# A change to a kernel

A Trainium2 kernel in Tile. Each change is traced through the code before it is run; then its result is given, and at the end why.

## The inputs

From the reference program:

~~~python
D_MODEL = 1024
BATCH = 1
SEQ = 512
DEPTH = 2
BLOCK = 128
A_WIDTH = D_MODEL // 2
A_HEAD_DIM = 64
A_HEADS = A_WIDTH // A_HEAD_DIM
A_KV_HEADS = A_HEADS // 4
WINDOW = 128
B_WIDTH = D_MODEL - A_WIDTH
SSM_GROUP = 16
SSM_GROUPS = B_WIDTH // SSM_GROUP
SSM_STATE = 64
DT_MIN = 0.001
DT_MAX = 0.1
C_WIDTH = D_MODEL
C_HEADS = A_HEADS
C_HEAD_DIM = C_WIDTH // C_HEADS
C_KV_HEADS = C_HEADS // 4
IDX_HEADS = 8
IDX_DIM = 64
TOPK_MAX = 256
NUM_BUCKETS = 32
REL_MAX_DIST = 1024
EPS = 1e-6
NEG_INF = -1e30
EVEN_SPLITS = (A_WIDTH, A_KV_HEADS * A_HEAD_DIM, A_KV_HEADS * A_HEAD_DIM, A_WIDTH, B_WIDTH, B_WIDTH)
ODD_SPLITS = (C_WIDTH, C_KV_HEADS * C_HEAD_DIM, C_KV_HEADS * C_HEAD_DIM, C_WIDTH,
              IDX_HEADS * IDX_DIM, IDX_DIM, IDX_HEADS)
N_EVEN = (DEPTH + 1) // 2
N_ODD = DEPTH // 2
HEAD_DIM = 64
N_HEADS_TOTAL = D_MODEL // HEAD_DIM
N_MEM_HEADS = 4
N_MIX_HEADS = N_HEADS_TOTAL - N_MEM_HEADS
D_MIX = N_MIX_HEADS * HEAD_DIM
MEM_TOKENS = 256
D_FF = 2816
def setup_inputs(seed=0):
    out = dict(first_inputs(seed))
    for name, value in second_inputs(seed + 1).items():
        if name != "x":
            out[name + "_2"] = value
    return out
def setup_inputs(seed=0):
    import zlib
    import numpy as np
    out = dict(_drawn_inputs(seed))
    spreads = {}
    factors = {'norm_g': 3.103,
     'ev_q_norm_g': 8.0,
     'ev_k_norm_g': 8.0,
     'ev_sinks': 4.864,
     'ev_ssm_log_dt': 3.827,
     'ev_ssm_a_re': 200.0,
     'ev_ssm_a_im': 3.757,
     'ev_ssm_b_re': 4.757,
     'ev_ssm_b_im': 4.728,
     'ev_ssm_c_re': 4.676,
     'ev_ssm_c_im': 4.864,
     'ev_glu_b': 8.0,
     'od_q_norm_g': 8.0,
     'od_k_norm_g': 8.0,
     'norm_mem_2': 4.65,
     'conv_b_2': 18.815,
     'norm_ffn_2': 3.645,
     'b_forget_2': 54.024}
    for name, (base, spread) in spreads.items():
        noise = np.random.default_rng([zlib.crc32(name.encode()), seed]).standard_normal(out[name].shape)
        drawn = base * np.exp(spread * noise) if base else spread * noise
        out[name] = __import__('jax').numpy.asarray(drawn.astype(out[name].dtype))
    for name, factor in factors.items():
        out[name] = (out[name] * factor).astype(out[name].dtype)
    return out
~~~

## The kernel

This version passes the check below. Parts that the changes do not touch are left out, as marked.

~~~python
import math
from contextlib import ExitStack, nullcontext
import numpy as np
import concourse.bass as bass
import concourse.tile as tile
from concourse import mybir
F32 = mybir.dt.float32
F32R = mybir.dt.float32r
BF = mybir.dt.bfloat16
AF = mybir.ActivationFunctionType
OP = mybir.AluOpType
AX = mybir.AxisListType
PSUM = bass.MemoryType.PSUM
DRAM = bass.MemoryType.DRAM
S, D, NB = 512, 1024, 4
DFF, NFT = 2816, 22
NEAR = 8
EPS = 1e-6
BIG = 1e30
WSZ = 2080
def t5_buckets():
    b = np.arange(640)
    starts = list(range(16)) + T5_LARGE
    out = np.zeros(640, np.int64)
    for i, s in enumerate(starts):
        out[b >= s] = i
    return out
# ... lines 28 to 78 left out
def build(tc, t, out, dbg=None, upto=99):
    nc = tc.nc
    ctx = ExitStack()
    dbg = dbg or {}
    with ctx:
        _build(tc, nc, ctx, t, out, dbg, upto)
def _build(tc, nc, ctx, t, out, dbg, upto):
    V, A, G, PE = nc.vector, nc.scalar, nc.gpsimd, nc.tensor
    def pool(stack, name, bufs=1, **kw):
        return stack.enter_context(tc.tile_pool(name=name, bufs=bufs, **kw))
    def phase(stack, name, bufs=1, **kw):
        return pool(stack, name, bufs, reuse_waits="tile", **kw)
    cst = pool(ctx, "cst")
    rawp = pool(ctx, "rawp", 2)
    wp = pool(ctx, "wp", 2)
    nrm = pool(ctx, "nrm", 1)
# ... lines 95 to 98 left out
    def psum_phase(**tags):
        if banks:
            banks["st"].close()
        banks.clear()
        banks["st"] = ExitStack()
        assert sum(n_ * (2 if nm_ == "spp" else 1) for nm_, n_ in tags.items()) <= 8
        for nm_, n_ in tags.items():
            banks[nm_] = phase(banks["st"], "p_" + nm_, n_, space=PSUM)
    def pst(tag):
        return banks[tag].tile([128, 512], F32, tag=tag, name=tag)
    def acc():
        return pst("acc")
    def sps():
        return pst("sps")
    def spp():
        return banks["spp"].tile([128, 1024], F32, tag="spp", name="spp").rearrange("p (i k) -> p i k", i=2)
    def tps():
        return pst("tps")
    psum_phase(acc=2, ft=1, tps=2, sps=2, yp=1)
    ctx.callback(lambda: banks["st"].close())
    def dump(name, ap):
        if name in dbg:
            nc.sync.dma_start(dbg[name], ap.bitcast(F32) if ap.dtype == F32R else ap)
    ident = cst.tile([128, 128], F32, name="ident")
    A.dma_start(ident, t["ident"])
    identb = cst.tile([128, 128], BF, name="identb")
    swam = cst.tile([128, 256], BF, name="swam")
    mhalf = cst.tile([128, 16], F32, name="mhalf")
    V.memset(mhalf, -0.5)
    V.tensor_copy(identb, ident)
    def bcast_row(ap1d, n):
        return bass.AP(tensor=ap1d.tensor, offset=ap1d.offset, ap=[[0, 128], [1, n]])
    bias_d = drp.tile([8, 128, 640], F32, name="bias_d")
    bias_1 = drp.tile([8, 640], F32, name="bias_1")
    def bias_tables(pl, ps2):
        oh = pl.tile([32, 640], F32, name="oh", bufs=1)
        A.dma_start(oh, t["onehot"])
        rel = pl.tile([32, 8], F32, name="rel", bufs=1)
        A.dma_start(rel, t["rel_bias"])
        brow = pl.tile([8, 640], F32, name="brow", bufs=1)
        for ps, (c0, c1) in zip(ps2, ((0, 512), (512, 640))):
            PE.matmul(ps[:8, :c1 - c0], rel, oh[:, c0:c1], start=True, stop=True)
            A.activation(brow[:, c0:c1], ps[:8, :c1 - c0], AF.Copy, scale=-1.0)
        G.dma_start(bias_1, brow)
        G.dma_start(swam, t["swamask"])
    def bias_spread(ins):
        with tc.issue_after(ins):
            G.dma_start(bias_d.rearrange("h p x -> p h x"),
                        bass.AP(tensor=bias_1.tensor, offset=bias_1.offset, ap=[[0, 128], [640, 8], [1, 640]]))
    evq = [0, False]
    def urgent():
        return tc.high_priority()
    ring = {"n": 0, "extra": None, "lo": V}
    def ring_start(extra):
        ring["n"], ring["extra"] = 2, extra
    def slab(src, r0, kc, pieces, wpool=None, parts=None, lo_after=None):
        n = sum(p[1] for p in pieces)
        per = max(1, 1024 // n)
        pl = wpool
        if pl is None:
            ring["n"] += 1
            pl = ring["extra"] if ring["extra"] and ring["n"] % 3 == 0 else wp
        hi = pl.tile([128, WSZ], F32R, tag="wh", name="wh")[:, :kc * n].rearrange("p (k n) -> p k n", n=n)
        lo = pl.tile([128, WSZ], F32R, tag="wl", name="wl")[:, :kc * n].rearrange("p (k n) -> p k n", n=n)
        def part(k0, k1):
            raw = rawp.tile([128, 1024], F32, tag="raw", name="raw")[:, :(k1 - k0) * n].rearrange(
# ... lines 165 to 170 left out
            eng = G if ring["lo"] is G and k0 > 0 else V
            with urgent() if evq[1] else nullcontext():
                A.activation(hi[:, k0:k1], raw, AF.Copy)
                with tc.issue_after(lo_after()) if lo_after else nullcontext():
                    eng.tensor_tensor(lo[:, k0:k1], raw, hi[:, k0:k1].bitcast(F32), op=OP.subtract)
        for k0 in range(0, kc, per):
            f = lambda k0=k0: part(k0, min(kc, k0 + per))
            if parts is None:
                f()
            else:
                parts.append(f)
        return hi, lo
    def mm3(ps, lh, ll, rh, rl, first, last, pe=PE):
        pe.matmul(ps, lh, rh, start=first, stop=False)
        pe.matmul(ps, lh, rl, start=False, stop=False)
        pe.matmul(ps, ll, rh, start=False, stop=last)
    def fm(ps, w, c0, m, x, kc=8, pe=PE):
        wh, wl = w
        for k in range(kc):
            xh, xl = x(k)
            mm3(ps, wh[:, k, c0:c0 + m], wl[:, k, c0:c0 + m], xh, xl, k == 0, k == kc - 1, pe)
    def tm(ps, w, x, kc=8, pe=PE):
        wh, wl = w
        for k in range(kc):
            xh, xl = x(k)
            mm3(ps, xh, xl, wh[:, k], wl[:, k], k == 0, k == kc - 1, pe)
    class Xt:
        pass
    def rstd_of(ss, n, div):
        r = sml.tile([128, 16], F32, tag="rstd", name="rstd", bufs=4)
        V.tensor_scalar(r[:, :n], ss, 1.0 / div, EPS, op0=OP.mult, op1=OP.add)
        r2 = sml.tile([128, 16], F32, tag="rstd2", name="rstd2", bufs=4)
        G.tensor_tensor(r2[:, :n], r[:, :n], mhalf[:, :n], op=OP.pow)
        return r2[:, :n]
    def norm_scale(hb, gb, xn, prev=None):
        ss = sml.tile([128, 4], F32, tag="ss", name="ss", bufs=4)
        hv = [slice(0, 512), slice(512, 1024)]
        for i in range(2):
            A.activation(xn[:, hv[i]], hb[:, hv[i]], AF.Square, accum_out=ss[:, i:i + 1])
        with tc.issue_after(prev) if prev is not None else nullcontext():
            V.tensor_scalar(ss[:, 2:3], ss[:, 0:1], 1.0 / D, EPS, op0=OP.mult, op1=OP.add)
        V.scalar_tensor_tensor(ss[:, 3:4], ss[:, 1:2], 1.0 / D, ss[:, 2:3], op0=OP.mult, op1=OP.add)
        r = sml.tile([128, 1], F32, tag="rs1", name="rs1", bufs=4)
        G.tensor_tensor(r, ss[:, 3:4], mhalf[:, :1], op=OP.pow)
        for i in range(2):
            last = V.scalar_tensor_tensor(xn[:, hv[i]], hb[:, hv[i]], r, gb[:, hv[i]], op0=OP.mult, op1=OP.mult)
        return last.ins
    def load_gain(gap, eng=A):
        gb = nrm.tile([128, 1024], F32, tag="gb", name="gb")
        eng.dma_start(gb, bcast_row(gap, 1024))
        return gb
    def new_x():
        x = Xt()
        x.h = [xp.tile([128, 4, 512], F32R, tag="x", name="xh") for _ in range(2)]
        x.l = [xp.tile([128, 4, 512], F32R, tag="x", name="xl") for _ in range(2)]
        return x
    turned = [None]
    def to_x(xn, hdst, ldst, nk=8, tags=("tps", "tps"), view=lambda a: a):
        for half in range(nk // 4):
            ps = pst(tags[half])
            pv = ps.rearrange("p (k t) -> p k t", k=4)
            for k in range(4):
                turned[0] = PE.transpose(pv[:, k], xn[:, (half * 4 + k) * 128:(half * 4 + k + 1) * 128], ident).ins
            pv = view(pv)
            h_ = hdst(half)
            A.activation(h_, pv, AF.Copy)
            V.tensor_tensor(ldst(half), pv, h_.bitcast(F32), op=OP.subtract)
    def norm_block(hb, gb, x, tb, tags=("tps", "tps"), pl=None, put_off=None):
        xn = (pl or nrm).tile([128, 1024], F32, tag="xn", name="xn")
        norm_scale(hb, gb, xn)
        sl = slice(tb * 128, (tb + 1) * 128)
        def rest():
            to_x(xn, lambda hf: x.h[hf][:, :, sl], lambda hf: x.l[hf][:, :, sl], tags=tags)
        if put_off:
            put_off(rest)
        else:
            rest()
    def xk(x, c0=0, c1=512):
        return lambda k: (x.h[k // 4][:, k % 4, c0:c1], x.l[k // 4][:, k % 4, c0:c1])
    h = None
    def out_proj(ws, cat, tb, tags):
        for half in range(2):
            ps = pst(tags[half])
            for q in range(2):
                tm(ps[:, q * 256:(q + 1) * 256], ws[half * 2 + q], cat)
            hv = h[:, tb, half * 512:(half + 1) * 512]
            V.tensor_tensor(hv, ps, hv, op=OP.add)
    def wout_slabs(src, ph):
        return [slab(src, 0, 8, [(c * 256, 256)], wpool=wp if c < 2 else ph) for c in range(4)]
    def wpools(st_):
        ring["extra"] = None
        ring["lo"] = V
        return phase(st_, "wo", 2)
    class Steps:
        def __init__(self):
            self.q = []
        def later(self, n, f):
            self.q.append([n, f])
        def tick(self):
            for e in self.q:
                e[0] -= 1
            due = [e for e in self.q if e[0] <= 0]
            self.q = [e for e in self.q if e[0] > 0]
            for e in due:
                e[1]()
        def drain(self):
            while self.q:
                self.tick()
    class Chain:
        def __init__(self):
            self.last = None
        def put(self, op, *a, **k):
            if self.last is None:
                self.last = op(*a, **k).ins
            else:
                with tc.issue_after(self.last):
                    self.last = op(*a, **k).ins
        def matmul(self, *a, **k):
            self.put(PE.matmul, *a, **k)
        def transpose(self, *a, **k):
            self.put(PE.transpose, *a, **k)
    pend = []
    def flush():
        while pend:
            pend.pop(0)()
    def evac(dst, src):
        evq[0] += 1
        if evq[0] % 3 == 0 and not evq[1]:
            V.tensor_copy(dst, src)
        else:
            A.activation(dst, src, AF.Copy)
    def by_i(ap):
        return ap.rearrange("p (j i) -> p i j", i=4)
    def norm_block1(hb, gb, x, tb, pl, prev):
        xn = pl.tile([128, 1024], F32, tag="xn", name="xn")
        last = norm_scale(hb, gb, xn, prev)
        def dst(a):
            return a.rearrange("p k (i t j) -> p t k i j", i=4, t=NB)[:, tb]
        to_x(xn, lambda hf: dst(x.h[hf]), lambda hf: dst(x.l[hf]),
             view=lambda pv: pv.rearrange("p k (j i) -> p k i j", i=4))
        return last
    def xhalf(x, half):
        return lambda k: tuple(a[k // 4][:, k % 4].rearrange("p (i j) -> p i j", i=4)[:, :, half * 64:half * 64 + 64]
                               for a in (x.h, x.l))
    st1 = ExitStack()
# ... lines 316 to 321 left out
    xin = [n0.tile([128, 1024], F32, name=f"xin{tb}", bufs=1) for tb in range(NB)]
    def load_x(tb):
        nc.sync.dma_start(xin[tb], xf[tb * 128:(tb + 1) * 128, :])
    gb = load_gain(t["norm_g"][0])
    for tb in range(NB):
        load_x(tb)
# ... lines 328 to 333 left out
    prm = pp.tile([16, 3, 128], F32, name="prm")
    for i, nm in enumerate(("ev_ssm_a_re", "ev_ssm_a_im")):
        A.dma_start(prm[:, i].rearrange("g (q p) -> g q p", q=2), t[nm][0].rearrange("(q g) p -> g q p", q=2))
    ldt = pp.tile([16, 2], F32, name="ldt")
    A.dma_start(ldt, t["ev_ssm_log_dt"][0].rearrange("(q g) -> g q", q=2))
    qT = l1.tile([128, 4, 512], F32, name="qT")
    kT = l1.tile([128, 2, 512], F32, name="kT")
    vt = l1.tile([128, 4, 128], F32, name="vt")
    def head_norm(src, nh, dh, dsts):
        with urgent():
            sq = pj.tile([128, 256], F32, tag="sq", name="sq", bufs=1)
            A.activation(sq[:, :nh * dh], src, AF.Square)
            ss = sml.tile([128, 4], F32, tag="ssh", name="ssh")
            V.tensor_reduce(ss[:, :nh], sq[:, :nh * dh].rearrange("p (h d) -> p h d", d=dh), axis=AX.X, op=OP.add)
            r = rstd_of(ss[:, :nh], nh, dh)
            for dst in dsts:
                V.tensor_tensor(dst, src.rearrange("p (h d) -> p h d", d=dh),
                                r.rearrange("p (h o) -> p h o", o=1).to_broadcast([128, nh, dh]), op=OP.mult)
    kvparts = []
    w = slab(w_in1, 0, 8, [(512, 256)], parts=kvparts, lo_after=lambda: normed[1])
    normed = []
    keep = {}
    def keep_warm(n):
        if not keep:
            keep["z"] = pp.tile([128, 640], BF, name="zeros")
            G.memset(keep["z"], 0.0)
            keep["ps"] = pst("yp")
        for _ in range(n):
            PE.matmul(keep["ps"], keep["z"][:, :128], keep["z"][:, 128:], start=True, stop=True)
    keep_warm(20)
    def norm_half(half):
        for tb in (2 * half, 2 * half + 1):
            normed.append(norm_block1(xin[tb], gb, x1, tb, n0, normed[-1] if normed else None))
            if half == 0:
                with tc.issue_after(turned[0]):
                    keep_warm(4)
    c1 = Chain()
    def kv_half(half):
        kvf, kn = [], {}
        for part in range(2):
            ps = acc()
            fm(ps[:, :256].rearrange("p (i j) -> p i j", i=4), w, part * 128, 128, xhalf(x1, half), pe=c1 if half else PE)
            f_ = pj.tile([128, 256], F32, tag="qn", name="kvf", bufs=2)
            evac(by_i(f_), ps[:, :256].rearrange("p (i j) -> p i j", i=4))
            kvf.append(f_)
        pe = c1 if half else PE
        def norm(q):
            ps = sps()
            for part in range(2):
                pe.transpose(ps[:, part * 128:(part + 1) * 128], kvf[part][:, q * 128:(q + 1) * 128], ident)
            kn2 = pj.tile([128, 2, 2, 64], F32, tag="kn2", name="kn2", bufs=2)
            head_norm(ps[:, :128], 2, 64, [kn2[:, :, r] for r in range(2)])
            evac(vt[:, 2 * half + q], ps[:, 128:256])
            kn[q] = kn2
        def turn(q):
            sl = slice((2 * half + q) * 128, (2 * half + q + 1) * 128)
            tp = pst("ft")
            for i in range(2):
                pe.transpose(tp[:, i * 128:(i + 1) * 128], kn[q][:, i].rearrange("p a d -> p (a d)"), ident)
            A.activation(kT[:, :, sl], tp[:, :256].rearrange("p (a t) -> p a t", a=2), AF.Copy, scale=qgs[:, 1:2])
        return [lambda: norm(0), lambda: norm(1), lambda: turn(0), lambda: turn(1)]
    norm_half(0)
    for f in kvparts:
        f()
    tmp = nrm.tile([128, 1024], F32, tag="xn", name="tmp")
# ... lines 399 to 404 left out
    for i, nm in enumerate(("ev_ssm_c_re", "ev_ssm_c_im")):
        for hf in range(2):
            nc.sync.dma_start(crow[:, i, hf].rearrange("r (q p) -> r q p", q=2),
                              t[nm][0].rearrange("(q f g) o p -> f (g o) q p", q=2, f=2)[hf])
    mkd = pp.tile([128, 16], F32, name="mkd")
    nc.sync.dma_start(mkd, t["maskd"])
    qg = cst.tile([128, 4], F32, name="qg")
# ... lines 412 to 416 left out
    qgs = cst.tile([128, 4], F32, name="qgs")
# ... lines 418 to 420 left out
    def ctile():
        return tab.tile([128, 512], F32, tag="ctmp", name="ctmp", bufs=2)
    with tc.issue_after(normed[1]):
        V.tensor_copy(prm[:, 2].rearrange("g (q p) -> g q p", q=2),
                      ldt.rearrange("g (q o) -> g q o", o=1).to_broadcast([16, 2, 64]))
    prmps = sps()
    with tc.issue_after(turned[0]):
        for i in range(3):
            PE.transpose(prmps[:, i * 16:(i + 1) * 16], prm[:, i], ident[:16, :16])
    pt = pp.tile([128, 3, 16], F32, name="pt")
    V.tensor_copy(pt, prmps[:, :48].rearrange("p (a b) -> p a b", a=3))
# ... lines 432 to 434 left out
    are, aim = pt[:, 0], pt[:, 1]
    sc = tab.tile([128, 24, 16], F32, name="sc")
    dt_, z, mag, m8, ang, kk, rr, sn, cs, sh2, den, fr, fi, nre, t1, t2 = [sc[:, i] for i in range(16)]
    A.activation(dt_, pt[:, 2], AF.Exp)
    V.tensor_tensor(z, are, dt_, op=OP.mult)
# ... lines 440 to 442 left out
    MAGIC = 12582912.0
# ... lines 444 to 456 left out
    pw = tab.tile([128, 2, 16, 9], F32, name="pw")
# ... lines 458 to 461 left out
    def cmul_pow(dst, src, w, u):
        ng = min(16, 256 // w)
        for a in range(0, 16, ng):
            gg = slice(a, a + ng)
            ta = ctile()[:, :2 * ng * w].rearrange("p (r g w) -> p r g w", r=2, w=w)
            tb_ = ctile()[:, :2 * ng * w].rearrange("p (r g w) -> p r g w", r=2, w=w)
            def ub(i):
                return u[:, i, gg].rearrange("p (o g q) -> p o g q", o=1, q=1).to_broadcast([128, 2, ng, w])
            V.tensor_tensor(ta, src[:, :, gg], ub(0), op=OP.mult)
            V.tensor_tensor(tb_, src[:, :, gg], ub(1), op=OP.mult)
            V.tensor_tensor(dst[:, 0, gg], ta[:, 0], tb_[:, 1], op=OP.subtract)
            V.tensor_tensor(dst[:, 1, gg], ta[:, 1], tb_[:, 0], op=OP.add)
    uu = tab.tile([128, 2, 16], F32, name="uu")
# ... lines 475 to 479 left out
    V.tensor_tensor(t1, are, are, op=OP.mult)
# ... lines 481 to 483 left out
    V.tensor_tensor(t1, nre, are, op=OP.mult)
# ... lines 485 to 487 left out
    V.tensor_tensor(t1, nim, are, op=OP.mult)
# ... lines 489 to 491 left out
    bb = tab.tile([128, 2, 16, 16], F32, name="bb")
    def fb(f):
        return f.rearrange("p (g o) -> p g o", o=1).to_broadcast([128, 16, 16])
# ... lines 495 to 501 left out
    for i in range(2):
        for hf in range(2):
            PE.transpose(cpv[:, i, hf], crow[:, i, hf], ident)
    cc = tab.tile([128, 2, 16, 16], F32, name="cc")
    A.activation(cc.rearrange("p r g o -> p (r g o)"), cps, AF.Copy)
    cbd = tab.tile([128, 2, 4, 2, 16], F32, name="cbd")
    V.memset(cbd, 0.0)
    pb = tab.tile([128, 2, 16, 8], F32, name="pb")
# ... lines 510 to 521 left out
    def bias_read(dst, h0, nh, m0, n):
        G.dma_start(dst, bass.AP(tensor=bias_d.tensor, offset=bias_d.offset + h0 * 128 * 640 + 127 + m0,
                                 ap=[[639, 128], [128 * 640, nh], [1, n]]))
    dm = sp_.tile([128, 32, 16], F32, name="dm")
# ... lines 526 to 528 left out
    u2 = sp_.tile([128, 32, 4, 16], F32, name="u2")
    for cs_ in range(2):
        w = slab(w_in1, 0, 8, [(1280 + cs_ * 256, 256)])
        for i in range(4):
            ps = acc()
            tm(ps[:, :256], w, xk(x1, i * 128, i * 128 + 128), pe=c1)
            if kv_rest:
                kv_rest.pop(0)()
            evac(u2[:, cs_ * 16:(cs_ + 1) * 16, i, :], ps[:, :256].rearrange("p (g x) -> p g x", x=16))
    dump("u2", u2)
    shm = nrm.tile([128, 1024], F32, tag="gb", name="shm").rearrange("p (t c) -> p t c", t=8)
    nc.sync.dma_start(shm, t["shift"])
    yh = ytp.tile([128, 4, 512], F32R, name="yh")
    yl = ytp.tile([128, 4, 512], F32R, name="yl")
    cst_ = {}
    def core_a(qu):
        g0 = qu * 4
        gs = slice(g0, g0 + 4)
        zb = sp_.tile([128, 2, 4, 8, 16], F32, tag="zb", name="zb")
        def tt():
            return ctile().rearrange("p (g s i) -> p g s i", g=4, s=8)
        def pbb(i):
            return pb[:, i, gs].rearrange("p g (s o) -> p g s o", o=1).to_broadcast([128, 4, 8, 16])
        def bbb(i):
            return bb[:, i, gs].rearrange("p g (o i) -> p g o i", o=1).to_broadcast([128, 4, 8, 16])
# ... lines 554 to 558 left out
        cp = sp_.tile([128, 2, 4, 8, 16], F32, tag="cp", name="cp", bufs=2)
        def pwb(i):
            return pw[:, i, gs, 1:9].rearrange("p g (s o) -> p g s o", o=1).to_broadcast([128, 4, 8, 16])
        def ccb(i):
            return cc[:, i, gs].rearrange("p g (o i) -> p g o i", o=1).to_broadcast([128, 4, 8, 16])
        for i in range(2):
            gt = nrm.tile([128, 1024], F32, tag="xn", name="gt").rearrange("p (a g s i) -> p a g s i", a=2, g=4, s=8)
# ... lines 566 to 578 left out
        bt = sp_.tile([128, 2, 4, 128], F32, tag="bt", name="bt")
# ... lines 580 to 589 left out
        c7 = sp_.tile([128, 128], F32, tag="c7", name="c7")
# ... lines 591 to 593 left out
        k0 = sp_.tile([128, 8, 8, 16], F32, tag="k0", name="k0", bufs=2)
# ... lines 595 to 600 left out
        uq = sp_.tile([128, 8, 64], F32, tag="uq", name="uq", bufs=2)
# ... lines 602 to 616 left out
    def core_b(qu):
        gs, cp, k0, uq, buv = cst_[qu]
        def eb(i):
            return et[:, i, gs, :64].rearrange("p (o g) c -> p o g c", o=1).to_broadcast([128, 2, 4, 64])
        def rt():
            return ctile().rearrange("p (r g c) -> p r g c", r=2, g=4)
# ... lines 623 to 625 left out
        zz = sp_.tile([128, 2, 4, 64], F32, tag="zz", name="zz")
        V.tensor_tensor(zz[:, 0], ta[:, 0], tb_[:, 1], op=OP.add)
        V.tensor_tensor(zz[:, 1], ta[:, 1], tb_[:, 0], op=OP.subtract)
        mt = sp_.tile([128, 4, 64], F32, tag="mt", name="mt")
# ... lines 630 to 654 left out
        if qu % 2 == 0:
            cst_["gy"] = sp_.tile([128, 8, 2, 64], F32, tag="gy", name="gy")
        gy = cst_["gy"]
        s_ = sp_.tile([128, 512], F32, tag="s_", name="s_")
# ... lines 659 to 663 left out
        if qu % 2 == 1:
            hf = qu // 2
            for th in range(2):
# ... lines 667 to 672 left out
                A.activation(hv, pv, AF.Copy)
                V.tensor_tensor(lv, pv, hv.bitcast(F32), op=OP.subtract)
    core_a(0)
    et = tab.tile([128, 2, 16, 65], F32, name="et")
    V.tensor_copy(uu[:, 0], cs)
    V.tensor_copy(uu[:, 1], sn)
    def square_u():
        t12 = sc[:, 14:16]
        V.tensor_tensor(t12, uu, uu, op=OP.mult)
        V.scalar_tensor_tensor(uu[:, 1], uu[:, 0], 2.0, uu[:, 1], op0=OP.mult, op1=OP.mult)
        V.tensor_tensor(uu[:, 0], t12[:, 0], t12[:, 1], op=OP.subtract)
# ... lines 684 to 697 left out
    steps = Steps()
    def q_turn(qn, cs_, sl):
        tp = pst("ft")
        for i in range(2):
            PE.transpose(tp[:, i * 128:(i + 1) * 128], qn[:, 2 * i:2 * i + 2].rearrange("p a d -> p (a d)"), ident)
        with urgent():
            A.activation(qT[:, 2 * cs_:2 * cs_ + 2, sl], tp[:, :256].rearrange("p (a t) -> p a t", a=2), AF.Copy,
                         scale=qgs[:, 0:1])
    for cs_ in range(2):
        w = slab(w_in1, 0, 8, [(cs_ * 256, 256)])
        for i in range(4):
            sl = slice(i, 512, 4)
            ps = acc()
            tm(ps[:, :256], w, xk(x1, i * 128, i * 128 + 128))
            qn = pj.tile([128, 4, 64], F32, tag="qn", name="qn", bufs=2)
            head_norm(ps[:, :256], 4, 64, [qn])
            steps.tick()
            steps.later(1, lambda a=(qn, cs_, sl): q_turn(*a))
    steps.drain()
    dump("qT", qT)
    dump("kT", kT)
    pjx.close()
    def silu2(pl, dst, ps):
        th_ = pl.tile([128, 512], F32, tag="th", name="th_", bufs=1)
        with urgent():
            A.activation(th_, ps, AF.Tanh, scale=0.5)
            th_, ps = (a.rearrange("p (i j) -> p i j", i=4) for a in (th_, ps))
            V.scalar_tensor_tensor(by_i(dst), th_, 1.0, ps, op0=OP.add, op1=OP.mult)
    gbt = ytp.tile([128, 4, 512], F32, name="gbt")
# ... lines 727 to 732 left out
    gat = l1.tile([128, 4, 512], F32, name="gat")
# ... lines 734 to 743 left out
    h = hp.tile([128, 4, 1024], F32, name="h")
# ... lines 745 to 747 left out
    sb = l1b.tile([128, 8, 256], F32, name="sb")
# ... lines 749 to 752 left out
    for tb in range(NB):
        nc.sync.dma_start(h[:, tb], xf[tb * 128:(tb + 1) * 128, :])
    ch = l1b.tile([128, 4, 512], F32R, name="ch")
    cl = l1b.tile([128, 4, 512], F32R, name="cl")
    gbr = glp.tile([8, 128], F32, name="gbr")
    A.dma_start(gbr, t["ev_glu_b"].rearrange("o (a b) -> (o a) b", b=128))
    ps = sps()
    PE.transpose(ps[:, :8], gbr, ident[:8, :8])
    gbc = glp.tile([128, 8], F32, name="gbc")
    V.tensor_scalar(gbc[:, :4], ps[:, :4], 2.0, None, op0=OP.mult)
    V.tensor_scalar(gbc[:, 4:], ps[:, 4:8], 0.5, None, op0=OP.mult)
    glu_w, glu_rr = {}, {}
    kyx = lambda k: (yh[:, 2 * (k % 2) + k // 2], yl[:, 2 * (k % 2) + k // 2])
    def glu_piece(n):
        ft, part = divmod(n, 2)
        cs_, q = divmod(ft, 2)
        if n % 4 == 0:
            glu_w[cs_] = slab(t["ev_glu_w"][0], 0, 4, [(cs_ * 256, 256), (512 + cs_ * 256, 256)])
        w, ps = glu_w[cs_], pst("o" if n in (1, 3) else "misc")
        if part == 0:
            fm(ps, w, 256 + q * 128, 128, kyx, kc=4, pe=chain)
            th_ = glp.tile([128, 512], F32, tag="th", name="th_", bufs=1)
            A.activation(th_, ps, AF.Tanh, scale=0.25, bias=gbc[:, 4 + ft:5 + ft])
            glu_rr[ft] = glp.tile([128, 512], F32, tag="rr", name="rr_", bufs=2)
            V.scalar_tensor_tensor(glu_rr[ft], th_, 1.0, gbt[:, ft], op0=OP.add, op1=OP.mult)
        else:
            fm(ps, w, q * 128, 128, kyx, kc=4, pe=chain)
            rr_ = glu_rr[ft]
            V.scalar_tensor_tensor(rr_, ps, gbc[:, ft:ft + 1], rr_, op0=OP.add, op1=OP.mult)
            A.activation(ch[:, ft], rr_, AF.Copy, scale=0.125)
            V.scalar_tensor_tensor(cl[:, ft], rr_, 0.125, ch[:, ft].bitcast(F32), op0=OP.mult, op1=OP.subtract)
    def finish(steps, ws, cat, tb, gb, x, last, pl, chain=None, per=1):
        def norm():
            if last:
                norm_block(h[:, tb], gb, x, tb, pl=pl, put_off=pend.append)
            else:
                norm_block(h[:, tb], gb, x, tb, ("misc", "tps"), pl, lambda f: steps.later(4, f))
        tags = ("o", "misc") if last else ("misc", "misc")
        if chain is None:
            out_proj(ws, cat, tb, tags)
            norm()
            return
        bank = {}
        def quarter(c):
            half, q = divmod(c, 2)
            if q == 0:
                bank["ps"] = pst(tags[half])
            ps = bank["ps"]
            tm(ps[:, q * 256:(q + 1) * 256], ws[c], cat, pe=chain)
            if q == 1:
                hv = h[:, tb, half * 512:(half + 1) * 512]
                V.tensor_tensor(hv, ps, hv, op=OP.add)
            if c == 3:
# ... lines 806 to 808 left out
            else:
                steps.later(1, lambda: quarter(c + 1))
        quarter(0)
    a1x, at1 = ExitStack(), ExitStack()
    a1 = phase(a1x, "a1", side="right")
    snk = l1b.tile([128, 8], F32, name="snk")
    A.dma_start(snk, bcast_row(t["ev_sinks"][0], 8))
    nsnk = l1b.tile([128, 8], F32, name="nsnk")
    V.tensor_scalar(nsnk, snk, -1.0, None, op0=OP.mult)
    psum_phase(o=1, misc=1, spp=2, tps=2)
    steps = Steps()
    chain = Chain()
    f3 = lambda a: a.rearrange("p j q -> p (j q)")
    def l1_scores(qb, kv, st_):
        n = 128 if qb == 0 else 256
# ... lines 824 to 827 left out
        s2 = a1.tile([128, 4, 256], F32, tag="s2", name="s2", bufs=2)
        nm = a1.tile([128, 4], F32, tag="nm", name="nm", bufs=2)
        pv = spp().rearrange("p r (a k) -> p r a k", a=2)
        for i in range(2):
            for par in range(2):
                rw = slice(par * 64, par * 64 + 64)
                chain.matmul(pv[:, par, i, :n], qT[rw, 2 * kv + i, qs], kT[rw, kv, c0:c0 + n], start=True, stop=True)
        for i in range(2):
            for par in range(2):
                hd = 2 * i + par
                V.tensor_tensor_reduce(out=s2[:, hd, :n], in0=pv[:, par, i, :n], in1=sb[:, h0 + hd, 256 - n:],
                                       scale=1.0, scalar=3e38, op0=OP.add, op1=OP.min, accum_out=nm[:, hd:hd + 1])
        V.tensor_tensor(nm, nm, nsnk[:, hs], op=OP.min)
        es = a1.tile([128, 4], F32, tag="es", name="es", bufs=2)
# ... lines 842 to 852 left out
    def l1_turn(qb, kv, st_):
# ... lines 854 to 856 left out
        for jj in range(2):
            tp = tps()
            for i in range(2):
                for kb in range(nkb):
                    chain.transpose(tp[:, (i * nkb + kb) * 128:(i * nkb + kb + 1) * 128],
                                    s2[:, 2 * jj + i, kb * 128:(kb + 1) * 128], ident)
            pt_ = a1.tile([128, 4, 128], F32, tag="pt", name="pt_", bufs=3)
            evac(pt_[:, :2 * nkb].rearrange("p a q -> p (a q)"), tp[:, :nkb * 256])
            st_["pt", kv].append(pt_)
    def l1_values(qb, kv, st_):
        nkb = 1 if qb == 0 else 2
        c0 = 0 if qb == 0 else qb - 1
        if kv == 0:
            st_["po"] = pst("o")
        pov = st_["po"].rearrange("p (j q) -> p j q", j=4)
        for jj in range(2):
            pt_ = st_["pt", kv][jj]
            for kb in range(nkb):
                for i in range(2):
                    chain.matmul(pov[i * 64:(i + 1) * 64, 2 * kv + jj], vt[:, c0 + kb, kv * 64:(kv + 1) * 64],
                                 pt_[:, i * nkb + kb], start=kb == 0, stop=kb == nkb - 1)
    def l1_block(qb, st_):
        qs = slice(qb * 128, qb * 128 + 128)
        g2 = a1.tile([128, 4, 128], F32, tag="g2", name="g2")
        V.scalar_tensor_tensor(g2, st_["po"].rearrange("p (j q) -> p j q", j=4), 0.5, gat[:, :, qs],
                               op0=OP.mult, op1=OP.mult)
        ah = a1.tile([128, 4, 128], F32R, tag="ah", name="ah", bufs=2)
        al = a1.tile([128, 4, 128], F32R, tag="al", name="al", bufs=2)
        A.activation(ah, g2, AF.Copy)
        V.tensor_tensor(al, g2, ah.bitcast(F32), op=OP.subtract)
        steps.later(2, lambda: finish(
            steps, wo, lambda k: (ah[:, k], al[:, k]) if k < 4 else (ch[:, k - 4, qs], cl[:, k - 4, qs]), qb, gb, x2,
            qb == 0, nrm if qb % 2 else a1, chain, 2))
    units = [(qb, kv) for qb in range(NB - 1, -1, -1) for kv in range(2)]
    sts = {qb: {} for qb in range(NB)}
    wo, gb, x2 = [], None, None
    for i in range(len(units) + 2):
        if i < len(units):
            qb, kv = units[i]
            if kv == 0:
                sts[qb]["sm"] = a1.tile([128, 8], F32, tag="sm", name="sm", bufs=2)
# ... lines 898 to 928 left out
    qT = l2.tile([128, 8, 512], F32, name="qT2")
    kT = l2.tile([128, 2, 512], F32, name="kT2")
    vt = l2.tile([128, 4, 256], F32, name="vt2")
    gat = l2.tile([128, 8, 512], F32, name="gat2")
    msk = [None] + [l2.tile([128, 128 * (qb + 1)], BF, name=f"msk{qb}") for qb in range(1, 4)]
# ... lines 934 to 938 left out
    def head_norm128(src, r0, dst):
        sq = ix.tile([128, 128], F32, tag="sq2", name="sq2", bufs=2)
        ss = sml.tile([128, 2], F32, tag="ssh2", name="ssh2", bufs=4)
        for i in range(2):
            A.activation(sq, src[:, i * 128:(i + 1) * 128], AF.Square, accum_out=ss[:, i:i + 1])
        r = rstd_of(ss, 2, 128)
        for i in range(2):
            V.tensor_scalar(dst[:, i], src[:, i * 128:(i + 1) * 128], r[:, i:i + 1], None, op0=OP.mult)
    steps = Steps()
    def qk_slab(w, dstT, h0, gcol, between=0):
        for tb in reversed(range(NB)):
# ... lines 950 to 954 left out
            qn = ix.tile([128, 2, 128], F32, tag="qn2", name="qn2", bufs=5)
            head_norm128(ps, 0, qn)
            def turn(qn=qn, sl=sl):
                tp = tps()
                for i in range(2):
                    PE.transpose(tp[:, i * 128:(i + 1) * 128], qn[:, i], ident)
                A.activation(dstT[:, h0:h0 + 2, sl], tp[:, :256].rearrange("p (a t) -> p a t", a=2), AF.Copy,
                             scale=gcol)
# ... lines 963 to 969 left out
    for tb in reversed(range(NB)):
# ... lines 971 to 974 left out
    qiT = ix.tile([128, 4, 512], F32, name="qiT")
    kiT = ix.tile([128, 512], F32, name="kiT")
    wiT = ix.tile([72, 512], F32, name="wiT")
    wi = ix.tile([128, 4, 8], F32, name="wi")
# ... lines 979 to 985 left out
    for tb in range(NB):
# ... lines 987 to 995 left out
    causn = ix.tile([128, 128], F32, name="causn")
    V.tensor_scalar(causn, swam[:, 128:], -1.0, None, op0=OP.mult)
    scs = [ix.tile([128, 512], F32, tag=f"isc{qb}", name="isc")[:, :128 * (qb + 1)] for qb in range(1, NB)]
    def index_score(qb, hp):
# ... lines 1000 to 1003 left out
        chain = Chain()
# ... lines 1005 to 1007 left out
        for i in range(2):
            hd = 2 * hp + i
            rl = ix.tile([128, 512], F32, tag="rl", name="rl", bufs=2)
# ... lines 1011 to 1019 left out
    def topk_rounds(nr):
        for qb, r in rounds[:nr]:
            s_ = scs[qb - 1]
            m8_ = ix.tile([128, 8], F32, tag=f"m8{qb}", name="m8_")
            V.max(out=m8_, in_=s_)
            V.match_replace(out=s_, in_to_replace=m8_, in_values=s_, imm_value=-3e38)
            if r == 15:
                V.tensor_scalar(msk[qb], s_, -2e38, BIG, op0=OP.is_gt, op1=OP.mult)
        del rounds[:nr]
# ... lines 1029 to 1032 left out
    for cs_ in range(4):
        w = slab(w_in2, 0, 8, [(1536 + cs_ * 256, 256)])
        for q in range(2):
# ... lines 1036 to 1038 left out
            th_ = ix.tile([128, 512], F32, tag="rl", name="th2", bufs=2)
# ... lines 1040 to 1047 left out
    gb = load_gain(t["norm_mix_2"][0])
    x3 = new_x()
    psum_phase(o=2, misc=1, sps=3, tps=2)
    steps = Steps()
    def l2_score(qb, hd, st_):
        n = 128 * (qb + 1)
        qs = slice(qb * 128, qb * 128 + 128)
        bt_ = a2e.tile([128, 512], F32, tag="bt", name="bt_", bufs=3)
# ... lines 1056 to 1059 left out
        s2 = a2e.tile([128, 512], F32, tag="s2", name="s2", bufs=4)
# ... lines 1061 to 1067 left out
    def l2_value(qb, hd, st_):
# ... lines 1069 to 1077 left out
        pt_ = a2e.tile([128, 512], F32, tag="pt", name="pt_", bufs=3)
# ... lines 1079 to 1082 left out
    def l2_group(qb, hg, st_):
        qs = slice(qb * 128, qb * 128 + 128)
        g2 = a2.tile([128, 4, 128], F32, tag="g2", name="g2")
        V.scalar_tensor_tensor(g2, st_["po", hg].rearrange("p (j q) -> p j q", j=4), 0.5,
                               gat[:, hg * 4:hg * 4 + 4, qs], op0=OP.mult, op1=OP.mult)
        ah = a2.tile([128, 4, 128], F32R, tag="ah", name="ah", bufs=3)
        al = a2.tile([128, 4, 128], F32R, tag="al", name="al", bufs=3)
# ... lines 1090 to 1098 left out
    for i in range(len(units) + 2):
        if i < len(units):
            qb, hd = units[i]
            if hd == 0:
                sts[qb]["nm"] = a2.tile([128, 8], F32, tag="nm", name="nm", bufs=2)
                sts[qb]["sm"] = a2.tile([128, 8], F32, tag="sm", name="sm", bufs=2)
# ... lines 1105 to 1117 left out
    def mem_load(i):
        mx = ExitStack()
        mw = phase(mx, "mw", side="right")
        gm = mw.tile([128, 1024], F32, name="gm")
        A.dma_start(gm, bcast_row(t["norm_mem_2"][i], 1024))
        mi = [mw.tile([128, 1024], F32, name=f"mi{b}") for b in range(2)]
        for b in range(2):
            nc.sync.dma_start(mi[b], t["mem_2"][0, b * 128:(b + 1) * 128, :])
        mh = [mw.tile([128, 4, 256], F32R, name=f"mh{j}") for j in range(2)]
        ml = [mw.tile([128, 4, 256], F32R, name=f"ml{j}") for j in range(2)]
        return mx, mw, gm, mi, mh, ml
    def mem_norm(ops):
        mx, mw, gm, mi, mh, ml = ops
        for b in range(2):
            xn = mw.tile([128, 1024], F32, tag="xn", name="xn", bufs=1)
            norm_scale(mi[b], gm, xn)
            sl = slice(b * 128, b * 128 + 128)
            to_x(xn, lambda hf: mh[hf][:, :, sl], lambda hf: ml[hf][:, :, sl])
# ... lines 1136 to 1149 left out
    def attn34(li, x3, w_in, w_out_ap, gain_next):
        stx = ExitStack()
        lp = phase(stx, "lp", side="right")
        qT = lp.tile([128, 6, 512], F32, name="qT3")
        kT = lp.tile([128, 6, 512], F32, name="kT3")
        qmT = lp.tile([128, 2, 512], F32, name="qmT")
        kmT = lp.tile([128, 2, 256], F32, name="kmT")
        vm = lp.tile([128, 2, 256], F32, name="vm")
# ... lines 1158 to 1162 left out
        def wo_early():
            if not wop:
                wop.append(phase(stx, "wo", 2, side="right"))
            wo.append(slab(w_out_ap, 0, 8, [(len(wo) * 256, 256)], wpool=wop[0]))
        if li == 0:
            vt = lp.tile([128, 4, 780], F32, name="vt3")
            sel = lp.tile([128, 12], F32R, name="sel")
            c24 = lp.tile([128, 512], F32R, name="c24")
            nlm = lp.tile([128, 512], F32, name="nlm")
# ... lines 1172 to 1181 left out
            bf = fp.tile([128, 12], F32, name="bf")
            A.dma_start(bf, bcast_row(t["b_forget_2"][0], 12))
            self_ = fp.tile([128, 12], F32, name="self_")
            A.dma_start(self_, t["sel"])
            V.tensor_copy(sel, self_)
            zt = fp.tile([128, 6, 4, 12], F32, name="zt")
# ... lines 1188 to 1205 left out
            cf = fp.tile([12, 512], F32, name="cf")
            on = fp.tile([12, 512], F32, name="on")
            V.memset(on, 1.0)
            lf = fp.tile([12, 512], F32, name="lf")
# ... lines 1210 to 1231 left out
        else:
            vt = lp.tile([128, 4, 768], F32, name="vt4")
            steps = Steps()
            nlm = lp.tile([128, 512], F32, name="nlm")
            A.dma_start(nlm, t["nlogm"])
            rope = fp.tile([128, 4, 2, 64], F32, name="rope")
            A.dma_start(rope, t["rope"].rearrange("(b p) r d -> p b r d", p=128))
            for c in range(6):
# ... lines 1240 to 1247 left out
                for tb in range(NB):
# ... lines 1249 to 1253 left out
                    ra = fp.tile([128, 4, 2, 32], F32, tag="ra", name="ra", bufs=3)
                    rb = fp.tile([128, 4, 2, 32], F32, tag="rb", name="rb", bufs=2)
# ... lines 1256 to 1261 left out
                    V.tensor_tensor(ra, ra, rb, op=OP.add)
                    def turn(ra=ra, sl=sl, c=c, dst=dst, sc_=sc_):
                        tp = tps()
                        for i in range(2):
                            PE.transpose(tp[:, i * 128:(i + 1) * 128],
                                         ra[:, 2 * i:2 * i + 2].rearrange("p h a d -> p (h a d)"), ident)
                        A.activation(dst[:, (c % 3) * 2:(c % 3) * 2 + 2, sl],
                                     tp[:, :256].rearrange("p (a t) -> p a t", a=2), AF.Copy, scale=sc_)
# ... lines 1270 to 1290 left out
        gb = load_gain(gain_next)
        xn_ = new_x()
        psum_phase(o=1, misc=1, spp=2, tps=2)
        steps = Steps()
        chain = Chain()
        def width(qb, js):
            return 128 * (qb + 1) if js[0] < 6 else 256
        def score(qb, js, st_):
# ... lines 1299 to 1315 left out
            ps_ = [ae.tile([128, 512], F32, tag="p2", name="p2", bufs=6) for _ in range(2)]
# ... lines 1317 to 1334 left out
        def turn_p(qb, js, st_):
            n = width(qb, js) * len(js)
            st_["pt", js] = []
            for p2 in st_["p", js]:
                tp = tps()
                for kb in range(n // 128):
                    chain.transpose(tp[:, kb * 128:(kb + 1) * 128], p2[:, kb * 128:(kb + 1) * 128], ident)
                pt_ = ae.tile([128, 512], F32, tag="pt", name="pt_", bufs=2)
                evac(pt_[:, :n], tp[:, :n])
                st_["pt", js].append(pt_)
# ... lines 1345 to 1357 left out
        def group(qb, hg, st_):
            po = st_["po", hg]
            ah = ap_.tile([128, 4, 128], F32R, tag="ah", name="ah", bufs=3)
            al = ap_.tile([128, 4, 128], F32R, tag="al", name="al", bufs=3)
            A.activation(f3(ah), po, AF.Copy)
            V.tensor_tensor(f3(al), po, f3(ah).bitcast(F32), op=OP.subtract)
            st_["a", hg] = (ah, al)
            if hg == 1:
                steps.later(1, lambda: finish(
                    steps, wo, lambda k: (st_["a", k // 4][0][:, k % 4], st_["a", k // 4][1][:, k % 4]), qb, gb, xn_,
                    qb == order[-1], nrm, chain))
# ... lines 1369 to 1372 left out
        for i in range(len(units) + 3):
# ... lines 1374 to 1378 left out
            if i < len(units):
                qb, js = units[i]
                if js[0] == 0:
                    sts[qb]["nm"] = ae.tile([128, 16], F32, tag="nm", name="nm", bufs=2)
                    sts[qb]["sm"] = ae.tile([128, 16], F32, tag="sm", name="sm", bufs=2)
# ... lines 1384 to 1398 left out
    def ffn(li, xn_, after):
# ... lines 1400 to 1404 left out
        psum_phase(tps=2, sps=1, acc=5)
        cr = fp.tile([44, 4, 128], F32, name="cr")
# ... lines 1407 to 1412 left out
        cw = gp.tile([128, 4, 44], F32, name="cw")
        V.tensor_copy(cw.rearrange("p a b -> p (a b)"), ps[:, :176])
        gt = []
        def up_slab(ft):
            return slab(t["w_up_2"][li], 0, 8, [(ft * 128, 128), (DFF + ft * 128, 128)])
        ghs, gls, gh4 = [], [], {}
        def split_g(k, pl, i):
            if i % 4 == 0:
                gh4[0] = pl.tile([128, 4, 512], F32R, tag="x", name="gh", bufs=4 if pl is xp else 2)
            gl = gp.tile([128, 512], F32R, tag="g", name="gl", bufs=NFT + 2)
            A.activation(gh4[0][:, i % 4], gt[k], AF.Copy)
            V.tensor_tensor(gl, gt[k], gh4[0][:, i % 4].bitcast(F32), op=OP.subtract)
            ghs.append(gh4[0][:, i % 4])
            gls.append(gl)
# ... lines 1427 to 1434 left out
        for ft in range(NFT):
# ... lines 1436 to 1442 left out
            for q in range(2):
# ... lines 1444 to 1449 left out
                c_ = fp.tile([128, 512], F32, tag=f"c{q}", name="c_", bufs=2)
# ... lines 1451 to 1456 left out
            sg = fp.tile([128, 512], F32, tag="sg", name="sg", bufs=2)
            A.activation(sg, cv[1], AF.Silu)
            g = gp.tile([128, 512], F32, tag="g", name="g", bufs=NFT + 2)
# ... lines 1460 to 1467 left out
        steps = Steps()
        for half in range(2):
# ... lines 1470 to 1501 left out
    x5 = []
    def after0(tb, pl, put_off):
        if not gb5:
            gb5.append(load_gain(t["norm_mix_2"][1]))
        if not x5:
            x5.append(new_x())
        norm_block(h[:, tb], gb5[0], x5[0], tb, pl=pl, put_off=put_off)
# ... lines 1509 to 1517 left out
    def after1(tb, pl, put_off):
        if not gbf:
            gbf.append(load_gain(t["norm_final_2"]))
        xn = pl.tile([128, 1024], F32, tag="xn", name="xn")
        norm_scale(h[:, tb], gbf[0], xn)
        for i, eng in enumerate((nc.sync, A)):
            eng.dma_start(out[0, tb * 128:(tb + 1) * 128, i * 512:(i + 1) * 512], xn[:, i * 512:(i + 1) * 512])
    ffn(1, x6, after1)
    dump("h6", h)
_OUTS = [((1, 512, 1024), "float32")]
def kernel(**inputs):
# ... lines 1529 to 1534 left out
    for name, a in named.items():
        a = np.ascontiguousarray(a)
        arrays[f"in_{name}_dram"] = a
        aps[name] = nc.dram_tensor(f"in_{name}_dram", a.shape, mybir.dt.from_np(a.dtype), kind="ExternalInput").ap()
    o = nc.dram_tensor("out_0_dram", _OUTS[0][0], F32, kind="ExternalOutput").ap()
# ... lines 1540 to 1544 left out
~~~

## The check

Each version is built for the chip and then run in the instruction-level simulator with its race detector on. The run must end, and the outputs must be finite and agree with the reference within bounds. A version can fail by a data race, a semaphore race, a deadlock, NaN or inf, wrong values, a read of memory that it has not written, or a refusal by the build. The simulator fills memory that was never written with NaN and refuses most reads of bytes that still belong to an earlier tile. Tile gives a tile its slot at its first write; tiles of one tag take their slots in the order in which the code first writes them, while other ready work may be reordered; a deadlock over slots is found when the kernel is built.

## Change 1, to the kernel above

~~~diff
--- before.py
+++ after.py
@@ -225,22 +225,22 @@
         x.l = [xp.tile([128, 4, 512], F32R, tag="x", name="xl") for _ in range(2)]
         return x
     turned = [None]
-    def to_x(xn, hdst, ldst, nk=8, tags=("tps", "tps"), view=lambda a: a):
+    def to_x(xn, hdst, ldst, nk=8, tags=("tps", "tps"), view=lambda a: a, pe=PE):
         for half in range(nk // 4):
             ps = pst(tags[half])
             pv = ps.rearrange("p (k t) -> p k t", k=4)
             for k in range(4):
-                turned[0] = PE.transpose(pv[:, k], xn[:, (half * 4 + k) * 128:(half * 4 + k + 1) * 128], ident).ins
+                turned[0] = pe.transpose(pv[:, k], xn[:, (half * 4 + k) * 128:(half * 4 + k + 1) * 128], ident)
             pv = view(pv)
             h_ = hdst(half)
             A.activation(h_, pv, AF.Copy)
             V.tensor_tensor(ldst(half), pv, h_.bitcast(F32), op=OP.subtract)
-    def norm_block(hb, gb, x, tb, tags=("tps", "tps"), pl=None, put_off=None):
+    def norm_block(hb, gb, x, tb, tags=("tps", "tps"), pl=None, put_off=None, pe=PE):
         xn = (pl or nrm).tile([128, 1024], F32, tag="xn", name="xn")
         norm_scale(hb, gb, xn)
         sl = slice(tb * 128, (tb + 1) * 128)
         def rest():
-            to_x(xn, lambda hf: x.h[hf][:, :, sl], lambda hf: x.l[hf][:, :, sl], tags=tags)
+            to_x(xn, lambda hf: x.h[hf][:, :, sl], lambda hf: x.l[hf][:, :, sl], tags=tags, pe=pe)
         if put_off:
             put_off(rest)
         else:
@@ -365,7 +365,7 @@
         for tb in (2 * half, 2 * half + 1):
             normed.append(norm_block1(xin[tb], gb, x1, tb, n0, normed[-1] if normed else None))
             if half == 0:
-                with tc.issue_after(turned[0]):
+                with tc.issue_after(turned[0].ins):
                     keep_warm(4)
     c1 = Chain()
     def kv_half(half):
@@ -424,7 +424,7 @@
         V.tensor_copy(prm[:, 2].rearrange("g (q p) -> g q p", q=2),
                       ldt.rearrange("g (q o) -> g q o", o=1).to_broadcast([16, 2, 64]))
     prmps = sps()
-    with tc.issue_after(turned[0]):
+    with tc.issue_after(turned[0].ins):
         for i in range(3):
             PE.transpose(prmps[:, i * 16:(i + 1) * 16], prm[:, i], ident[:16, :16])
     pt = pp.tile([128, 3, 16], F32, name="pt")
@@ -786,7 +786,8 @@
             if last:
                 norm_block(h[:, tb], gb, x, tb, pl=pl, put_off=pend.append)
             else:
-                norm_block(h[:, tb], gb, x, tb, ("misc", "tps"), pl, lambda f: steps.later(4, f))
+                norm_block(h[:, tb], gb, x, tb, ("misc", "tps"), pl, lambda f: steps.later(4, f),
+                           chain or PE)
         tags = ("o", "misc") if last else ("misc", "misc")
         if chain is None:
             out_proj(ws, cat, tb, tags)
~~~

### Trace

1. The diff, hunk by hunk.
 - `to_x` gains `pe=PE`. Its transposes become `pe.transpose(...)`, and `turned[0]` stores the return value instead of `.ins`.
 - `norm_block` gains `pe=PE` and hands it to `to_x` inside `rest`.
 - `norm_half` and the `prmps` block now read `turned[0].ins`.
 - In `finish`, the non-last `norm_block` receives `chain or PE`. It touches PSUM tags `misc` and `tps`, and the TensorE order kept by `Chain`.
 - No tile, shape or pool size changes.

2. Does `turned[0].ins` exist where it is read? `Chain.transpose` is `self.put(PE.transpose, *a, **k)` with no return, so it yields None. The two printed readers follow `norm_block1`, whose `to_x` call passes no `pe`. There `PE.transpose` returns an object with `.ins`, as the old line used. The first reader comes after tb 0. The `prmps` reader follows `norm_half(0)`. Later None values are stored by `finish`, and no printed line reads them. This closes on the default `pe=PE`.

3. Is `chain or PE` well formed? `Chain` defines neither `__bool__` nor `__len__`, so an instance is true and is passed on. The positional arguments are `h[:, tb], gb, x, tb, ("misc","tps"), pl, lambda, chain`, which match `hb, gb, x, tb, tags, pl, put_off, pe`. In `finish`, `chain` is a parameter, so it is the caller's chain. The operands of the transposes are unchanged: F32 `xn` and `ident` in SBUF, 128x128 output in PSUM.

4. What does the chain add? Each `put` runs under `tc.issue_after(self.last)`, an edge from the new TensorE instruction to the previous chained one. All these edges point backwards in trace order. By themselves they form no cycle. A cycle needs a slot wait pointing the other way, such as this: a chained first write of a new tile waits for the release of an older tile of the same tag, while an access to that older tile is traced later and is chained too. The tags to examine are those with few slots and accesses spread over ticks.

5. `misc` has one slot in all three attention phases (`misc=1`). `quarter` opens a bank at q == 0 with `bank["ps"] = pst(tags[half])` and fills the second half at q == 1 from the next quarter. The next quarter may run a tick later through `steps.later(1, lambda: quarter(c + 1))`. `rest` first writes `pst("misc")` at half 0. The question is whether `rest` of one block can be traced between the two quarters of another.

6. First layer. The call passes `chain, 2`, so `per` is 2. Lines 806 to 808 are left out, so how `per` acts is unseen. The apparent reading is two quarters per tick: quarters 0 and 1 at tick s, 2 and 3 at s+1, `rest` at s+5. Under that reading each `misc` bank is completed within one call and `rest` never lands inside one. `glu_piece` also uses `misc`, but each call opens, fills and reads its bank in one piece. No cycle shows here.

7. Second layer. Its `finish` call lies in left-out lines of `l2_group`. Units are `(qb, hd)`, and the count per block is not fully printed. If there are eight heads per block, finishes are about 8 ticks apart. If that call passes `chain` with one quarter per tick, `rest` falls at s+7, before the next block's quarter 0 at s+8. That gives no overlap.

8. Third and fourth layers. `group` calls `finish(..., nrm, chain)` with `per=1`. The printed `else` branch then puts one quarter on each tick: quarter 0 at s, 1 at s+1, 2 at s+2, 3 at s+3. `norm` presumably runs at c == 3, and `steps.later(4, f)` places `rest` at s+7.

9. Spacing of two finishes there. `width` is `128 * (qb + 1)` for `js[0] < 6` and 256 otherwise, and `p2` tiles hold 512 columns, with `n = width(qb, js) * len(js)`.
 - For qb 3 and qb 2 one `js` fits per unit, so 6 units plus one memory unit (two at width 256) make 7.
 - For qb 1 the width is 256, so two fit, giving 3 plus 1, which is 4 units.
 - For qb 0 it is 3 or 4, depending on the packing.
 The lists `units` and `order` are left out, so these are the counts the widths allow. `finish` is called once per block, when `hg == 1`, so the gap to the next finish is the unit count of the next block.

10. Run gap 4: block X has quarter 0 at tick 0, and Y has quarter 0 at tick 4.
 - Y's quarter 1 runs at 5, quarter 2 at 6 and quarter 3 at 7.
 - X's `rest` was queued at tick 3 with count 4, so it is due at 7.
 - Y's quarter 3 was queued at tick 6 with count 1, so it is also due at 7.
 - `tick` collects `due` in queue order, so X's `rest` runs first.
 - Quarter 2 has opened and written a `misc` bank (`("misc","misc")`, or `("o","misc")` for a last block; half 1 is `misc` either way). X's `rest` then traces a transpose into a new `misc` tile, and quarter 3 afterwards writes the old one.

11. Before the change, `rest`'s transpose was unchained. It could wait for the slot while quarter 3's chained matmuls ran, the V add read `ps`, and the bank was released. After the change, quarter 3's first matmul carries an issue edge to `rest`'s last transpose. That is chained behind `rest`'s first transpose, which waits for the only `misc` slot. The slot is held by `ps` until quarter 3 and the V add have finished. That closes a cycle, which the build would report as a deadlock over slots.

12. Other gaps. Gap 7: `rest` at 7 is queued ahead of Y's quarter 0, so there is no overlap. Gap 3: Y's quarter 3 is at 6, before `rest` at 7, so it is clean. Gap 5: `rest` at 7 sits between quarters 1 and 2, so the bank is complete. Only gaps 4 and 6 collide.

13. Other tags. `tps` has two slots, and `turn_p` and `l1_turn` fill each tile in one piece before `evac`. The `o` bank stays open across units but `rest` does not write it. `xn` in `nrm` has one slot: at gap 4 X's `rest` at tick 7 precedes Y's `norm`, and no chained matmul before `rest` reads the newer `xn`. Blocks marked last go to `pend` with the default `PE` and are unchanged.

14. Weighing. No race, NaN or illegal operand appears, since the change only adds order. The standing fault is the `misc` cycle in `attn34`. It is certain if a four-unit block follows another block with one tick per unit. The left-out `order`, tick placement and lines 806 to 808 could avoid it. The forecast is a deadlock found at build. If the version passes instead, the riskiest access is `rest`'s first transpose into `misc`, and an unseen spacing must have kept it outside an open bank.

Verdict before the run: it deadlocks (chance of passing: 40 in 100).

### Result

The version deadlocked.

~~~text
DeadlockException: Deadlock detected!
Tile gb_11066 (needed by I-11067, InstDMACopy from kernel.py::220) is waiting for a slot of tag 'gb' (without tag= or offset=, a tile's tag is its name) of pool 'nrm' (bufs=1); all of that tag's slots are held by gb_7186.
Tile raw_8735 (needed by I-8736, InstDMACopy from kernel.py::168) is waiting for a slot of tag 'raw' (without tag= or offset=, a tile's tag is its name) of pool 'rawp' (bufs=2); all of that tag's slots are held by raw_8673, raw_8678.
Tile xn_8487 (needed by I-8489, InstActivation from kernel.py::209) is waiting for a slot of tag 'xn' (without tag= or offset=, a tile's tag is its name) of pool 'nrm' (bufs=1); all of that tag's slots are held by xn_8221.
Tile misc_8448 (needed by I-8449, InstMatmult from kernel.py::287) is waiting for a slot of tag 'misc' (without tag= or offset=, a tile's tag is its name) of pool 'p_misc' (bufs=1); all of that tag's slots are held by misc_8400.
If the tiles on a line above must be live at the same time, raise bufs= for their tag or give some of them another tag.
  line 1541, in kernel: with tile.TileContext(nc) as tc:
~~~

## Trying a fix

Steps 10 and 11 found this. `misc_8400` is the bank left half filled; `misc_8448`, wanted by chained `I-8449`, is `rest`'s first half, and `xn_8487` belongs to the quarter 3 traced after it. `rest` needs a bank that no later chained matmul must finish: `tps` supplies it.

~~~diff
--- before.py
+++ after.py
@@ -787,5 +787,5 @@
                 norm_block(h[:, tb], gb, x, tb, pl=pl, put_off=pend.append)
             else:
-                norm_block(h[:, tb], gb, x, tb, ("misc", "tps"), pl, lambda f: steps.later(4, f),
+                norm_block(h[:, tb], gb, x, tb, ("tps", "tps"), pl, lambda f: steps.later(4, f),
                            chain or PE)
         tags = ("o", "misc") if last else ("misc", "misc")
~~~

With both halves of `rest` in `tps`, its chained transposes no longer wait for the open `misc` bank, whatever the gap between blocks. The attention phases already give `tps` two slots, so the eight-bank total stays. Printed `tps` tiles are filled and read in one piece. The risk is an evacuation that waits for a `pt` slot freed by a value matmul traced after `rest`; the stage order is left out, but this looks unlikely. Chance of passing: 82 in 100.

The patched version passed the check.

The run confirms that taking `rest` off `misc` removes the deadlock; the patched version was not run on a chip. It cures the fault and keeps the chained transposes. It gives up the `misc` bank for the first half, so both halves now share the two `tps` slots with the turns. The feared `pt` wait did not stop the build. The run does not name the layer. No printed line shows another place to mend.

## Why change 1 failed

A `Chain` edge keeps trace order, and `misc=1` gives the tag one slot; both rules come from the code. An open bank whose remaining chained writes are traced later can then never be released once an earlier link of the chain waits for its slot.

Before the change the same gap was harmless, because `rest` used plain `PE` and could be overtaken by the quarter that completes the bank.

On a chip. The build stops while the instructions are being ordered, so no program exists and nothing reaches a chip.

The trace in hindsight. Steps 10 and 11 decided it. The result settles the doubt of step 14 that unseen lines might keep `rest` outside an open bank.

Step 4 is false in "Each `put` runs under `tc.issue_after(self.last)`": the first `put` of a chain, with `self.last is None`, runs bare. The cycle does not depend on it.

Steps 6, 7, 8 and 9 rested on left-out lines: how `per` acts, the caller in `l2_group`, where `norm()` is called, and how `units` are packed. The message confirms the slot cycle, but not that it arises in `attn34`. Step 13's account of `tps` agrees with the patched version.

To carry over. When deferred work is moved onto a strict issue chain, check each tag it opens: if every slot of that tag is held by an older tile that cannot be released before chained work traced later has run, the slot wait and the chain form a cycle. With one slot, a single open tile is enough.
